# A change to a kernel

A Trainium2 kernel in raw Bass. Each change is traced through the code before it is run; then its result is given, and at the end why.

## The inputs

From the reference program:

~~~python
D_MODEL = 1024
BATCH = 1
SEQ = 256
DEPTH = 2
GDN_HEADS = 4
GDN_DK = 128
GDN_DV = 128
CONV_WIDTH = 4
GDN_CHUNK = 64
ATT_HEADS = 4
ATT_DH = 128
IDX_HEADS = 4
IDX_DH = 64
TOPK_MAX = 256
Q_BLOCK = 128
GLA_HEADS = 4
GLA_DK = D_MODEL // 2 // GLA_HEADS
GLA_DV = D_MODEL // GLA_HEADS
GLA_RANK = 16
GLA_TAU = 16.0
GLA_CHUNK = 64
N_GROUPS = 4
EXPERTS_PER_GROUP = 8
N_EXPERTS = N_GROUPS * EXPERTS_PER_GROUP
TOP_K_EXPERTS = 2
D_EXPERT = 512
MOE_BLOCK = 128
ROPE_THETA = 10000.0
EPS = 1e-6
GDN_QK = GDN_HEADS * GDN_DK
GDN_V = GDN_HEADS * GDN_DV
ATT_W = ATT_HEADS * ATT_DH
EVEN_SPLITS = [GDN_QK, GDN_QK, GDN_V, GDN_V, GDN_HEADS, GDN_HEADS,
               ATT_W, ATT_W, ATT_W, IDX_HEADS * IDX_DH, IDX_DH, IDX_HEADS]
EVEN_IN = int(sum(EVEN_SPLITS))
EVEN_MIX = GDN_V + ATT_W
ODD_SPLITS = [GLA_HEADS * GLA_DK, GLA_HEADS * GLA_DK, GLA_HEADS * GLA_DV,
              GLA_HEADS * GLA_DV, GLA_RANK]
ODD_IN = int(sum(ODD_SPLITS))
ODD_MIX = GLA_HEADS * GLA_DV
def setup_inputs(seed=0):
    out = dict(first_inputs(seed))
    for name, value in second_inputs(seed + 1).items():
        if name != "x":
            out[name + "_2"] = value
    return out
def setup_inputs(seed=0):
    import zlib
    import numpy as np
    out = dict(_drawn_inputs(seed))
    spreads = {}
    factors = {'norm_mix': 2.814,
     'gdn_dt_bias': 8.0,
     'gdn_out_norm': 6.363,
     'gla_b_gate2': 3.718,
     'gla_out_norm': 8.0,
     'router_group_b': 8.0,
     'router_exp_b': 5.638,
     'b_gate_2': 8.0,
     'b_forget_2': 64.0,
     'mla_q_norm_2': 8.0,
     'mla_kv_norm_2': 8.0,
     'conv_b_2': 5.904,
     'conv_ln_g_2': 7.117,
     'conv_ln_b_2': 8.0,
     'b_router_group_2': 8.0,
     'b_router_expert_2': 7.271}
    for name, (base, spread) in spreads.items():
        noise = np.random.default_rng([zlib.crc32(name.encode()), seed]).standard_normal(out[name].shape)
        drawn = base * np.exp(spread * noise) if base else spread * noise
        out[name] = jnp.asarray(drawn.astype(out[name].dtype))
    for name, factor in factors.items():
        out[name] = (out[name] * factor).astype(out[name].dtype)
    return out
~~~

## The kernel

This version passes the check below. Parts that the changes do not touch are left out, as marked.

~~~python
from contextlib import ExitStack
import concourse.bass as bass
import concourse.mybir as mybir
import numpy as np
ALU = mybir.AluOpType
ACT = mybir.ActivationFunctionType
F32 = mybir.dt.float32
I32 = mybir.dt.int32
U32 = mybir.dt.uint32
AX = mybir.AxisListType
P = 128
D = 1024
KD = D // P
S = 256
NT = S // P
H = 4
CH = 64
NCH = S // CH
# ... lines 19 to 23 left out
NR = 6
SLOT = 4096
# ... lines 26 to 34 left out
EARLY = ("ones", "small", "quarters", "inv", "c", "norm_mix0", "ada_b0")
# ... lines 36 to 88 left out
def rows(v):
# ... lines 90 to 121 left out
class Engine:
# ... lines 123 to 128 left out
    def skip(self, name, n=1):
        base, k = self.seen.setdefault(name, (0, 0))
        self.seen[name] = (base, k + n)
    def due(self, name, n=1):
        if self.loops:
            assert name in self.loops[-1][0] or n == 0, f"{name} in a loop"
        self.skip(name, n)
        return self.value(name)
    def enter(self, i, per, start=0):
# ... lines 138 to 142 left out
        self.loops.append((per, saved))
    def leave(self, passes):
        per, saved = self.loops.pop()
        for name, k in per.items():
# ... lines 147 to 150 left out
dve_step act_step
inputs_in constants_in moment_ready glr_ready x_ready scaled_ready unit_done lin_read silu_c ada_copied ada_columns ada_read
sq_ready sum_ready rstd_ready norm_ready root_ready var_ready
table_arg table_ready conv_done conv_silu rot_ready rope_ready dots_ready relu_ready keep_ready
logits_ready max_ready exp_ready probs_ready turned turned_read attn_ready attn_read
# ... lines 156 to 162 stand in the diff
starts_ready slots_ready sorted_done sorted_even sorted_odd gathered xg_ready silu_ready hid_ready hid_turned hidT_ready results_ready gated_ready gated_turned gatedT_ready sum_done
mla_norm sb_pre sb_soft sb_rev sb_prob
fox_gate fox_cum fox_row convg_ready gate_read
branch_read gts_read gts_ready fill_read
stored
""".split()
def build(nc, a, vec_at, vec_w, dense_at, out):
    ctx = ExitStack()
    with ctx:
        slab_words = NR * SLOT + vec_w + 2 * KD * S + 2 * S + 18517
        slab = ctx.enter_context(nc.sbuf_tensor("slab", [P, slab_words], F32))
        psum = ctx.enter_context(nc.psum_tensor("psum", [P, 8, 512], F32))
        sems = {n: ctx.enter_context(nc.semaphore(n)) for n in SIGNALS}
# ... lines 176 to 178 left out
        for s in range(NR):
            sems[f"slot{s}"] = ctx.enter_context(nc.semaphore(f"slot{s}"))
        def view(at, *dims):
            n = int(np.prod(dims))
            assert 0 <= at and at + n <= slab_words, (at, dims, slab_words)
            v = slab[:, at:at + n]
            if len(dims) == 2:
                v = v.rearrange("p (a b) -> p a b", a=dims[0])
            if len(dims) == 3:
                v = v.rearrange("p (a b c) -> p a b c", a=dims[0], b=dims[1])
            return v
        ring = view(0, NR, SLOT)
        VEC = NR * SLOT
# ... lines 192 to 200 left out
        def v(name, *dims):
            at, n = vec_at[name]
            return view(VEC + at, *(dims or (n,)))
        ident, ones = v("ident"), v("ones")
        small = v("small")
        EPS6, EPS5, ONE, LQ, ZERO = (small[:, j:j + 1] for j in range(5))
        def banks(b, n, *dims):
            r = psum[:, b:b + n, :].rearrange("p a b -> p (a b)")
            m = int(np.prod(dims))
            r = r[:, 0:m]
            if len(dims) == 2:
                r = r.rearrange("p (a b) -> p a b", a=dims[0])
            if len(dims) == 3:
                r = r.rearrange("p (a b c) -> p a b c", a=dims[0], b=dims[1])
            return r
# ... lines 216 to 219 left out
        mm = nc.tensor.matmul
        V, A = nc.vector, nc.scalar
# ... lines 222 to 250 left out
        def _(sp):
            early = max(sum(vec_at[n]) for n in EARLY)
            sp.dma_start(vec[:, 0:early], a["vec"][:, 0:early]).then_inc(sems["inputs_in"], 16)
            sp.dma_start(xT.rearrange("p k n -> p (k n)"), a["xT"]).then_inc(sems["inputs_in"], 16)
            at = [0, 0, [None] * NR]
            def fill(f, free):
# ... lines 257 to 259 left out
                src, n = f
                sp.dma_start(ring[:, s, 0:n], src[:, 0:n]).then_inc(sems[f"slot{s}"], 16)
# ... lines 262 to 279 left out
            for l in range(2):
                if l == 0:
                    phase(ada1, ADA_FREE, ADA_FIRST)
                    phase(even_fills[0:2], EVEN_FREE[0:2], 0)
                    sp.dma_start(vec[:, early:], a["vec"][:, early:]).then_inc(sems["constants_in"], 16)
# ... lines 285 to 311 left out
        def accumulate(out_ap, pairs):
            for n, (lhs, rhs) in enumerate(pairs):
                ins = mm(out_ap, lhs, rhs, start=(n == 0), stop=(n == len(pairs) - 1), skip_group_check=True)
            return ins
        class Units:
# ... lines 317 to 323 left out
            def bank(self):
# ... lines 325 to 329 left out
        def pe_features(u, s, src, c0, first=None, width=512):
# ... lines 331 to 339 left out
        def pe_tokens(u, s, src, c0, n, tile, k=KD):
# ... lines 341 to 343 left out
        def act_unit(q, b, dst, func=ACT.Copy, n=512, shape=None, **kw):
            q.e.wait_ge(sems["unit_done"], q.due("unit_done"))
            src = psum[:, b % 4, 0:n]
            if shape is not None:
                src = src.rearrange("p (a b) -> p a b", a=shape)
            return A.activation(dst, src, func, **kw).then_inc(sems["lin_read"], 1)
        NSQ = view(A0 + 3200, KD, S)
        def act_squares(q, dst, wait=True):
            for b in range(KD // 2):
# ... lines 353 to 355 left out
                A.activation(dst[:, c, :], xT[:, c, :], ACT.Square, scale=D ** -0.5).then_inc(sems["sq_ready"], 1)
            act_root_table(q)
        def pe_square_sum(q, sq, bank, mean=False):
            for k in range(KD):
                if k % 2 == 0:
                    q.e.wait_ge(sems["sq_ready"], q.due("sq_ready"))
# ... lines 362 to 364 left out
            ins.then_inc(sems["moment_ready"], 1)
        def act_root_table(q):
            A.activation(ROOT, ONE, ACT.Sqrt)
        def act_root(q, dst, src):
            q.e.wait_ge(sems["moment_ready"], q.due("moment_ready"))
            A.activation(dst, src, ACT.Sqrt, bias=EPS6).then_inc(sems["root_ready"], 1)
        def dve_norm(q, gain, dst, done):
            q.e.wait_ge(sems["root_ready"], q.due("root_ready"))
            q.skip("moment_ready")
            V.reciprocal(rstd[:, 0, :], rstd[:, 0, :]).then_inc(sems["dve_step"], 1)
            q.e.wait_ge(sems["dve_step"], q.due("dve_step"))
# ... lines 376 to 395 left out
        def act_ada_rows(q, j, bank):
            q.e.wait_ge(sems["unit_done"], q.due("unit_done"))
            A.activation(ada_rows[:, j % 2, :], psum[:, bank, :], ACT.Copy).then_inc(sems["ada_copied"], 1)
# ... lines 399 to 428 left out
        def dve_ada(q, l, steps, first, last):
            q.e.wait_ge(sems["ada_read"], q.due("ada_read", steps))
            V.tensor_tensor(modc[:, first:last], mod_raw[:, l, first:last], v(f"ada_b{l}")[:, first:last], ALU.add).then_inc(sems["dve_step"], 1)
            q.e.wait_ge(sems["dve_step"], q.due("dve_step"))
        def dve_coef(q, half, gain):
            V.scalar_tensor_tensor(out=coef, in0=modc[:, 24 * half + 8:24 * half + 16], scalar=1.0, in1=gain,
                                   op0=ALU.add, op1=ALU.mult).then_inc(sems["dve_step"], 1)
            q.e.wait_ge(sems["dve_step"], q.due("dve_step"))
# ... lines 437 to 452 left out
            V.tensor_tensor(w, w, along(gain, NG + E), ALU.mult).then_inc(sems["dve_step"], 1)
            q.e.wait_ge(sems["dve_step"], q.due("dve_step"))
            V.tensor_reduce(sums[:, 0, :], tmp.rearrange("p k n -> p n k"), AX.X, ALU.add)
            V.tensor_reduce(sums[:, 1, :], w.rearrange("p k n -> p n k"), AX.X, ALU.add).then_inc(sems["weights_pre"], 1)
        def pe_router_weights(q, at, bank):
            q.e.wait_ge(sems["weights_pre"], q.due("weights_pre"))
            mm(psum[:, bank, 0:72], ones, view(at + 288, 72), start=True, stop=True).then_inc(sems["weights_sum"], 1)
# ... lines 460 to 467 left out
        def pe_turn_tokens(q, m, b, turn_banks, rbank):
# ... lines 469 to 477 left out
            for k in (2 * b, 2 * b + 1):
                ins = mm(psum[0:NG + E, rbank, 0:S], w[:, k, :], xT[:, k, :], start=(k == 0), stop=(k == KD - 1),
                         skip_group_check=True)
# ... lines 481 to 486 left out
                ins.then_inc(sems["router_turned"], 1)
# ... lines 488 to 492 left out
        def dve_token_scales(q, m):
            q.e.wait_ge(sems["dve_step"], q.due("dve_step"))
            for t in range(NT):
                ins = V.bn_aggr(spread[:, t, :], stats[:, t].rearrange("p a b -> p (a b)"))
            ins.then_inc(sems["dve_step"], 1)
            q.e.wait_ge(sems["dve_step"], q.due("dve_step"))
            mean, var = spread[:, :, 0], spread[:, :, 1]
            if m < 2:
                V.tensor_tensor(power, mean, mean, ALU.mult).then_inc(sems["dve_step"], 1)
                q.e.wait_ge(sems["dve_step"], q.due("dve_step"))
# ... lines 503 to 508 left out
                ins.then_inc(sems["dve_step"], 1)
                q.e.wait_ge(sems["dve_step"], q.due("dve_step"))
                ins = V.scalar_tensor_tensor(out=nmean, in0=mean, scalar=-1.0, in1=invs, op0=ALU.mult, op1=ALU.mult)
            ins.then_inc(sems["scale_ready"], 1)
            q.e.wait_ge(sems["scale_ready"], q.due("scale_ready"))
        def act_token_scales(q, m, turn_banks, rbank):
            q.skip("x_ready", 4)
# ... lines 516 to 518 left out
            A.activation(raw[0:NG + E, :], psum[0:NG + E, rbank, 0:S], ACT.Copy).then_inc(sems["router_read"], 1)
            q.e.wait_ge(sems["spread_ready"], q.due("spread_ready"))
            A.activation(power, power, ACT.Sqrt, bias=EPS6 if m < 2 else EPS5).then_inc(sems["spread_root"], 1)
            q.e.wait_ge(sems["scale_ready"], q.due("scale_ready"))
            q.e.wait_ge(sems["tokens_turned"], q.due("tokens_turned", 4))
            for t in range(NT):
                for n in range(2):
                    ins = A.activation(xN[:, t, 512 * n:512 * n + 512].rearrange("p (a b) -> p a b", a=2),
# ... lines 527 to 544 stand in the diff
                            pe_router_weights(q, weights_at, turn_banks[2])
                        else:
                            pe_turn_tokens(q, m, n - 1, turn_banks, out_banks[0])
            pe_turn_tokens(q, m, 3, turn_banks, out_banks[0])
        def dve_residual(q, m, out_banks, turn_banks):
            gate0 = 16
            for b, bank in enumerate(out_banks):
                q.e.wait_ge(sems["unit_done"], q.due("unit_done"))
                if m < 2:
                    for j in range(2):
                        k = 2 * b + j
                        ins = V.scalar_tensor_tensor(out=xT[:, k, :], in0=psum[:, bank, S * j:S * j + S],
# ... lines 557 to 566 left out
            dve_token_stats(q, 3, turn_banks).then_inc(sems["dve_step"], 1)
            dve_token_scales(q, m)
        class Attention:
# ... lines 570 to 584 left out
                                       op0=ALU.mult, op1=op).then_inc(sems["dve_step"], 1)
                q.e.wait_ge(sems["dve_step"], q.due("dve_step"))
# ... lines 587 to 593 left out
            def dve_probs(self, q, t):
                q.e.wait_ge(sems["exp_ready"], q.due("exp_ready"))
                V.reciprocal(self.sums[:, t, :], self.sums[:, t, :]).then_inc(sems["dve_step"], 1)
                q.e.wait_ge(sems["dve_step"], q.due("dve_step"))
                V.tensor_tensor(self.lg[:, t], self.lg[:, t], along(self.sums[:, t, :], S), ALU.mult)\
                    .then_inc(sems["probs_ready"], 1)
            def pe_turn(self, q):
                turned = banks(self.turn, 3, H, 3, P)
# ... lines 602 to 606 left out
                ins.then_inc(sems["turned"], 1)
            def act_turned(self, q):
                q.e.wait_ge(sems["turned"], q.due("turned"))
                A.activation(self.pT, banks(self.turn, 3, H, 3, P), ACT.Copy).then_inc(sems["turned_read"], 1)
            def pe_values(self, q, v_of, out_of):
                q.e.wait_ge(sems["turned_read"], q.due("turned_read"))
                for j in range(H):
                    h = self.order[j]
                    o = out_of(h)
                    mm(o, v_of(h, 0), self.pT[:, j, 0:2, :].rearrange("p a b -> p (a b)"), start=True, stop=False,
                       skip_group_check=True)
# ... lines 618 to 626 left out
        zs = view(A0 + 6180, H, S)
        mix = view(A0 + 7204, KD, S)
        ada_rows = view(A0 + 7204, 2, 512)
        R0 = A0 + 9252
# ... lines 631 to 641 left out
            V.tensor_copy(tab_f, tab_pos).then_inc(sems["dve_step"], 1)
            q.e.wait_ge(sems["dve_step"], q.due("dve_step"))
            for j, pos in ((0, 0), (1, 0), (2, 1)):
                V.tensor_scalar(tab_r, tab_f[:, pos, :], inv[:, j:j + 1], None, ALU.mult).then_inc(sems["dve_step"], 1)
                q.e.wait_ge(sems["dve_step"], q.due("dve_step"))
                V.tensor_scalar(tab_k, tab_r, 1.0 / TWO_PI, ROUND, ALU.mult, ALU.add).then_inc(sems["dve_step"], 1)
                q.e.wait_ge(sems["dve_step"], q.due("dve_step"))
                V.tensor_scalar(tab_k, tab_k, ROUND, None, ALU.subtract).then_inc(sems["dve_step"], 1)
                q.e.wait_ge(sems["dve_step"], q.due("dve_step"))
                V.scalar_tensor_tensor(out=tab_r, in0=tab_k, scalar=-C1, in1=tab_r, op0=ALU.mult, op1=ALU.add).then_inc(sems["dve_step"], 1)
                q.e.wait_ge(sems["dve_step"], q.due("dve_step"))
                V.scalar_tensor_tensor(out=tab_r, in0=tab_k, scalar=-C2, in1=tab_r, op0=ALU.mult, op1=ALU.add).then_inc(sems["dve_step"], 1)
                q.e.wait_ge(sems["dve_step"], q.due("dve_step"))
                V.tensor_scalar(tab_arg[:, j, 0, :], tab_r, PI, -PI, ALU.min, ALU.max)
                V.tensor_scalar(tab_r, tab_r, np.pi / 2, None, ALU.add).then_inc(sems["dve_step"], 1)
                q.e.wait_ge(sems["dve_step"], q.due("dve_step"))
                V.tensor_scalar(tab_k, tab_r, PI, -TWO_PI, ALU.is_gt, ALU.mult).then_inc(sems["dve_step"], 1)
                q.e.wait_ge(sems["dve_step"], q.due("dve_step"))
                V.tensor_tensor(tab_r, tab_r, tab_k, ALU.add).then_inc(sems["dve_step"], 1)
                q.e.wait_ge(sems["dve_step"], q.due("dve_step"))
                ins = V.tensor_scalar(tab_arg[:, j, 1, :], tab_r, PI, -PI, ALU.min, ALU.max)
                if j < 2:
                    ins.then_inc(sems["dve_step"], 1)
                    q.e.wait_ge(sems["dve_step"], q.due("dve_step"))
# ... lines 666 to 740 left out
                    ins.then_inc(sems["dve_step"], 1)
                    q.e.wait_ge(sems["dve_step"], q.due("dve_step"))
# ... lines 743 to 764 left out
                V.tensor_tensor(x, x, over(c, n), ALU.mult).then_inc(sems["dve_step"], 1)
                q.e.wait_ge(sems["dve_step"], q.due("dve_step"))
                ins = V.tensor_tensor(x, x, t1[:, 0:n, :], ALU.add)
                if n > 1:
                    ins.then_inc(sems["dve_step"], 1)
                    q.e.wait_ge(sems["dve_step"], q.due("dve_step"))
# ... lines 771 to 790 left out
                    V.tensor_scalar(score, relu[:, n, :], w, None, ALU.mult).then_inc(sems["dve_step"], 1)
                    q.e.wait_ge(sems["dve_step"], q.due("dve_step"))
                else:
                    V.scalar_tensor_tensor(out=score, in0=relu[:, n, :], scalar=w, in1=score,
                                           op0=ALU.mult, op1=ALU.add).then_inc(sems["dve_step"], 1)
                    q.e.wait_ge(sems["dve_step"], q.due("dve_step"))
# ... lines 797 to 802 left out
                V.max(best, work).then_inc(sems["dve_step"], 1)
                q.e.wait_ge(sems["dve_step"], q.due("dve_step"))
                V.match_replace(work, best, work, TAKEN).then_inc(sems["dve_step"], 1)
                q.e.wait_ge(sems["dve_step"], q.due("dve_step"))
            V.tensor_scalar(keep[:, t, :], work, (NEG + TAKEN) / 2, OFF, ALU.is_gt, ALU.mult).then_inc(sems["dve_step"], 1)
            q.e.wait_ge(sems["dve_step"], q.due("dve_step"))
# ... lines 809 to 835 left out
                dve_keep(q, t).then_inc(sems["dve_step"], 1)
                q.e.wait_ge(sems["dve_step"], q.due("dve_step"))
# ... lines 838 to 848 left out
        osq = view(R0 + 3072, 2 * H, S)
# ... lines 850 to 864 left out
            A.activation(nsq, cv[:, 0:8, :], ACT.Square).then_inc(sems["sq_ready"], 1)
        def pe_delta_norm(q):
            q.e.wait_ge(sems["sq_ready"], q.due("sq_ready"))
# ... lines 868 to 880 left out
            q.e.wait_ge(sems["dve_step"], q.due("dve_step"))
            V.scalar_tensor_tensor(out=g2, in0=g1, scalar=-1.0, in1=g1, op0=ALU.mult, op1=ALU.max).then_inc(sems["dve_step"], 1)
            q.e.wait_ge(sems["dve_step"], q.due("dve_step"))
            V.tensor_scalar(g1, g1, 0.0, None, ALU.max).then_inc(sems["gate_pre"], 1)
        def act_gates(q):
            q.e.wait_ge(sems["gate_pre"], q.due("gate_pre"))
            A.activation(beta, beta, ACT.Sigmoid)
            A.activation(g3, g2, ACT.Exp, scale=-1.0).then_inc(sems["act_step"], 1)
# ... lines 889 to 893 left out
            V.tensor_tensor(g1, g1, g3, ALU.add).then_inc(sems["dve_step"], 1)
            q.e.wait_ge(sems["dve_step"], q.due("dve_step"))
# ... lines 896 to 1036 left out
        def dve_inverse(q):
# ... lines 1038 to 1045 left out
            V.tensor_tensor(Pt, over(ident, TH), Lt, ALU.subtract).then_inc(sems["tri_read"], 1)
# ... lines 1047 to 1070 left out
        def pe_delta_scan(q):
            q.e.wait_ge(sems["state_ready"], q.due("state_ready"))
            for c in range(NCH):
# ... lines 1074 to 1082 left out
                for h in range(H):
                    o = banks(4, 2, H, S)[:, h, CH * c:CH * c + CH]
                    mm(o, Sst[:, h, :], cv[:, h, CH * c:CH * c + CH], start=True, stop=False, skip_group_check=True)
                    ins = mm(o, vnew[:, h, :], decT[:, t * H + h, CH * par:CH * par + CH], start=False, stop=True,
                             skip_group_check=True)
# ... lines 1088 to 1096 left out
        def dve_delta_scan(q):
# ... lines 1098 to 1100 left out
            for c in range(NCH):
# ... lines 1102 to 1106 left out
                if c < NCH - 1:
                    q.e.wait_ge(sems["dstate_ready"], q.due("dstate_ready"))
                    q.e.wait_ge(sems["scan_out"], q.due("scan_out"))
                    for h in range(H):
                        ins = V.scalar_tensor_tensor(
                            out=Sst[:, h, :], in0=Sst[:, h, :], scalar=egrow[:, h, CH * c + CH - 1:CH * c + CH],
                            in1=psum[:, 1, P * h:P * h + P], op0=ALU.mult, op1=ALU.add)
                    ins.then_inc(sems["state_ready"], 1)
# ... lines 1115 to 1139 stand in the diff
            pe_rope(q)
            pe_sparse(q)
            q.e.wait_ge(sems["attn_read"], q.due("attn_read"))
# ... lines 1143 to 1150 stand in the diff
            act_sparse(q)
            act_mats(q)
            act_delta_ada(q)
            act_delta_out(q)
            q.skip("unit_done", 4)
        def dve_even(q):
            q.e.wait_ge(sems["constants_in"], q.due("constants_in", 16))
            q.skip("unit_done", 17 + sum(ADA_STEPS))
# ... lines 1159 to 1181 left out
        eq, ek, eb, ed = (view(A0 + 9472 + 1024 * j, H, S) for j in range(4))
# ... lines 1183 to 1186 left out
        gsq = view(A0, KD, S)
# ... lines 1188 to 1220 left out
        def pe_gla_fill(q, n):
# ... lines 1222 to 1224 left out
            if j == 0 and c >= 2:
                q.e.wait_ge(sems["fill_read"], q.due("fill_read"))
# ... lines 1227 to 1230 left out
        def act_gla_fill(q, c):
            q.e.wait_ge(sems["unit_done"], q.due("unit_done"))
            A.activation(gr[:, 2 * c:2 * c + 2, :], banks(c % 2, 1, 2, S), ACT.Silu).then_inc(sems["fill_read"], 1)
        def dve_gla_gates(q):
# ... lines 1235 to 1240 left out
            V.scalar_tensor_tensor(out=eq, in0=la, scalar=-1.0, in1=la, op0=ALU.mult, op1=ALU.max).then_inc(sems["exp_arg"], 1)
            q.e.wait_ge(sems["exp_done"], q.due("exp_done"))
            V.scalar_tensor_tensor(out=ek, in0=la, scalar=0.0, in1=eq, op0=ALU.min, op1=ALU.subtract).then_inc(sems["dve_step"], 1)
# ... lines 1244 to 1249 left out
            mid, last = c[:, :, CH // 2 - 1], c[:, :, CH - 1]
            cut = 80.0 * TAU
            V.tensor_tensor(eq.rearrange("p h (c i) -> p (h c) i", i=CH), c, along(mid, CH), ALU.subtract).then_inc(sems["dve_step"], 1)
            q.e.wait_ge(sems["dve_step"], q.due("dve_step"))
            V.tensor_tensor(ed.rearrange("p h (c i) -> p (h c) i", i=CH), c, along(last, CH), ALU.subtract)
            V.tensor_scalar(eq, eq, cut, -cut, ALU.min, ALU.max).then_inc(sems["dve_step"], 1)
            q.e.wait_ge(sems["dve_step"], q.due("dve_step"))
            V.tensor_copy(ebl, last).then_inc(sems["exp_arg"], 1)
        def act_gla_gates(q):
            q.e.wait_ge(sems["exp_arg"], q.due("exp_arg"))
            A.activation(eq, eq, ACT.Exp, scale=-1.0).then_inc(sems["act_step"], 1)
            q.e.wait_ge(sems["act_step"], q.due("act_step"))
            A.activation(eq, eq, ACT.Ln, bias=ONE).then_inc(sems["exp_done"], 1)
        def act_gla_gates2(q):
# ... lines 1264 to 1267 left out
            A.activation(ebl, ebl, ACT.Exp, scale=1.0 / TAU).then_inc(sems["act_step"], 1)
            q.e.wait_ge(sems["act_step"], q.due("act_step"))
            A.activation(eq, eq, ACT.Exp, scale=1.0 / TAU).then_inc(sems["exp_done"], 1)
# ... lines 1271 to 1297 left out
        def pe_gla_scan(q):
            q.e.wait_ge(sems["att_read"], q.due("att_read"))
            outs = banks(4, 4, 2 * H, S)
            for c in range(NCH):
# ... lines 1302 to 1308 left out
                for h in range(H):
                    for i in range(2):
                        o = outs[:, 2 * h + i, CH * c:CH * c + CH]
                        mm(o, gS[:, h, P * i:P * i + P], eb[:, h, CH * c:CH * c + CH], start=True, stop=False, skip_group_check=True)
                        ins = mm(o, gv[:, t, S * h + P * i:S * h + P * i + P], att[:, par, t * H + h, :], start=False, stop=True,
                                 skip_group_check=True)
                ins.then_inc(sems["scan_out"], 1)
                pe_gla_fill(q, c)
            pe_gla_fill(q, NCH)
        def dve_gla_scan(q):
            for c in range(NCH - 1):
                q.e.wait_ge(sems["dstate_ready"], q.due("dstate_ready"))
                q.e.wait_ge(sems["scan_out"], q.due("scan_out"))
                for h in range(H):
                    ins = V.scalar_tensor_tensor(out=gS[:, h, :], in0=gS[:, h, :], scalar=ebl[:, NCH * h + c:NCH * h + c + 1],
                                                 in1=psum[:, 2 + h // 2, S * (h % 2):S * (h % 2) + S], op0=ALU.mult, op1=ALU.add)
                ins.then_inc(sems["state_ready"], 1)
            q.skip("dstate_ready")
            q.skip("scan_out")
# ... lines 1328 to 1373 stand in the diff
            act_gla_out(q)
            q.skip("unit_done", 4)
        def dve_gla(q):
            q.skip("unit_done", 13)
            dve_gla_gates(q)
            dve_gla_qk(q)
            q.skip("lin_read", 4)
# ... lines 1381 to 1385 left out
            dve_router_weights2(q, 1, GLA_TURN[2])
            dve_residual(q, 1, GLA_OUT, GLA_TURN)
# ... lines 1388 to 1426 left out
        def pe_ranks(q, rbank):
            q.e.wait_ge(sems["route_done"], q.due("route_done"))
            mm(psum[:, rbank, 128:192], v("cum"), chosen.rearrange("p a b -> p (a b)"), start=True, stop=False,
               skip_group_check=True)
            mm(psum[:, rbank, 160:224], ones, over(chosen[:, 0, :], NT), start=False, stop=False, skip_group_check=True)
            mm(psum[:, rbank, 192:224], ones, chosen[:, 1, :], start=False, stop=True, skip_group_check=True)\
                .then_inc(sems["ranks_ready"], 1)
        def dve_route(q, m, rbank):
# ... lines 1435 to 1475 left out
            V.tensor_tensor(rank, psum[:, rbank, 128:192].rearrange("p (t e) -> p t e", t=NT), chosen, ALU.mult).then_inc(sems["dve_step"], 1)
# ... lines 1477 to 1480 left out
            ins.then_inc(sems["place_ready"], 1)
            q.e.wait_ge(sems["place_ready"], q.due("place_ready"))
            V.tensor_reduce(most, counts, AX.X, ALU.max)
            V.tensor_tensor_scan(starts_f, ones[:, 0:E], counts, 0.0, ALU.mult, ALU.add).then_inc(sems["dve_step"], 1)
# ... lines 1485 to 1503 left out
        def dve_route2(q):
# ... lines 1505 to 1519 left out
            V.reciprocal(den, den).then_inc(sems["dve_step"], 1)
# ... lines 1521 to 1530 left out
        def pe_clear(which):
            for b in which:
                mm(psum[:, b, :], v("zeros"), v("causal"), start=True, stop=False, skip_group_check=True)
        def pe_gather(q):
            for k in range(KD):
# ... lines 1536 to 1542 stand in the diff
                if k >= 2:
                    read = "sorted_odd" if k % 2 else "sorted_even"
                    q.e.wait_ge(sems[read], q.due(read))
                accumulate(psum[:, 2 + k % 2, :],
                           [(xN[:, t, P * k:P * k + P], order[:, 0, t, :]) for t in range(NT)])\
# ... lines 1548 to 1550 left out
        def act_sort(q, m):
            gain, shift = gains(m)
            for k in range(0, KD, 2):
                q.e.wait_ge(sems["sorted_done"], q.due("sorted_done", 1 + (k > 0)))
                A.activation(xs[:, k, 0:2 * S], psum[:, 2, :], ACT.Identity, scale=gain[:, k:k + 1], bias=shift[:, k:k + 1])\
                    .then_inc(sems["sorted_even"], 1)
            q.skip("sorted_done")
# ... lines 1558 to 1573 left out
        def pe_pair(q, kind, first, sort):
# ... lines 1575 to 1609 left out
            for half in range(2):
                for f in range(fc):
                    for e in range(2):
                        row = f if kind == 1 else 2 * e + f
                        ins = mm(psum[CAP * e:CAP * e + CAP, 2 + half, :], hidT[:, f, CAP * e:CAP * e + CAP],
                                 sl(down[e], 4)[:, row, 512 * half:512 * half + 512], start=(f == 0), stop=(f == fc - 1),
                                 skip_group_check=True)
            ins.then_inc(sems["unit_done"], 1)
            q.e.wait_ge(sems["gated_ready"], q.due("gated_ready"))
            for t in range(NT):
                ins = nc.tensor.transpose(psum[:, 1, P * t:P * t + P], gated[:, t].rearrange("p a b -> p (a b)"), ident)
            ins.then_inc(sems["gated_turned"], 1)
# ... lines 1622 to 1633 stand in the diff
        def window(e, at):
            first = e.value_load(starts[0:1, at:at + 1] if isinstance(at, int) else starts[0:1, bass.ds(at, 1)],
                                 min_val=0, max_val=2 * S)
            return xs[:, :, bass.ds(first, CAP)]
        def act_pair(q, kind, ahead, sort=None):
# ... lines 1639 to 1641 left out
            if sort is not None:
# ... lines 1643 to 1645 left out
            if ahead is not None:
# ... lines 1647 to 1673 left out
        def pe_experts(q, kind, passes):
            n = PAIRS[kind]
            per = {f"slot{(q.slot + j) % NR}": 16 for j in range(NR)}
# ... lines 1677 to 1685 left out
        def pe_finish(q, m):
# ... lines 1687 to 1698 left out
            q.e.wait_ge(sems["scale_ready"], q.due("scale_ready"))
# ... lines 1700 to 1712 left out
        def dve_finish(q, m):
# ... lines 1714 to 1732 left out
            scale, centre = psum[:, 4, 0:S], psum[:, 4, S:2 * S]
# ... lines 1734 to 1738 left out
            else:
                for b in range(4):
                    x = xT[:, 2 * b:2 * b + 2, :]
                    V.tensor_tensor(x, x, over(scale, 2), ALU.mult).then_inc(sems["dve_step"], 1)
# ... lines 1743 to 1785 left out
        def pe_over(pe, m, src, fc, gates_turned, results_read):
            with pe.If(pe.value_load(flags[0:1, m:m + 1]) > CAP):
                pe.wait_ge(sems["gatedT_ready"], gates_turned)
                pe.wait_ge(sems["results_ready"], results_read)
                mm(psum[:, 0, 0:P], v("zeros"), ident, start=True, stop=True).then_inc(over_sem(m, "used"), 1)
# ... lines 1791 to 1843 left out
        def pool_over(pool, m, w, fc):
            group = 2 if fc == 4 else 4
            pool.wait_ge(sems["starts_ready"], m + 1)
            with pool.If(pool.value_load(flags[0:1, m:m + 1]) > CAP):
                with pool.Fori(0, E // group) as i:
                    for g in range(group):
                        for f in range(fc):
                            pool.wait_ge(over_sem(m, "used"), i * (group * fc) + (g * fc + f + 1))
                            for j in range(2):
                                if fc == 4:
                                    src = w[i, 2 * j + g].rearrange("p (k n) -> p k n", k=KD)[:, :, P * f:P * f + P]
                                else:
                                    src = w[i, 3 * (g // 2) + g % 2].rearrange("p (k n) -> p k n", k=KD)[:, :, 256 * j + P * f:256 * j + P * f + P]
# ... lines 1857 to 1875 stand in the diff
            if m >= 2:
                q.e.wait_ge(sems["norm_ready"], q.due("norm_ready", KD))
            pe_over(q.e, m, src, 4 if kind == 1 else 2, q.value("gatedT_ready") + 1, q.value("results_ready") + 2)
            pe_finish(q, m)
        def act_moe(q, m, kind, turn_banks, rbank):
            act_token_scales(q, m, turn_banks, rbank)
# ... lines 1882 to 1928 left out
        def pe_mix2_in(q, l):
# ... lines 1930 to 1947 left out
            q.e.wait_ge(sems["sq_ready"], q.due("sq_ready"))
            accumulate(psum[:, 7, 0:S], [(ones, mla_sq[:, k, :]) for k in range(2)])
            mm(psum[:, 7, S:2 * S], ones, mla_sq[:, 2, :], start=True, stop=True).then_inc(sems["sum_ready"], 1)
# ... lines 1951 to 1978 left out
        def act_mix2_in(q):
# ... lines 1980 to 1985 left out
            A.activation(mla_sq[:, 2, :], psum[:, 3, 0:S], ACT.Square).then_inc(sems["sq_ready"], 1)
# ... lines 1987 to 1994 left out
            A.activation(stat[:, 1, :], psum[:, 7, S:2 * S], ACT.Ln, bias=EPS5, scale=1.0 / 128).then_inc(sems["act_step"], 1)
            q.e.wait_ge(sems["act_step"], q.due("act_step"))
            A.activation(stat, stat, ACT.Exp, scale=-0.5, bias=ZERO).then_inc(sems["rstd_ready"], 1)
# ... lines 1998 to 2025 left out
        def pe_fill_read(q):
            q.e.wait_ge(sems["fill_read"], q.due("fill_read", q.unread))
            q.unread = 0
        def act_fill(q, l, n, bank):
# ... lines 2030 to 2036 left out
            ins.then_inc(sems["fill_read"], 1)
# ... lines 2038 to 2071 left out
        def pe_sums(q, src, sq, n, bank):
            q.e.wait_ge(sems["sq_ready"], q.due("sq_ready"))
            accumulate(psum[:, bank, S:2 * S], [(ones, src[:, k, :]) for k in range(n)])
            accumulate(psum[:, bank, 0:S], [(ones, sq[:, k, :]) for k in range(n)]).then_inc(sems["moment_ready"], 1)
        def dve_variance(q, n, total, squares):
            q.e.wait_ge(sems["moment_ready"], q.due("moment_ready"))
# ... lines 2078 to 2082 left out
        def act_deviation(q):
            q.e.wait_ge(sems["var_ready"], q.due("var_ready"))
            A.activation(stat[:, 1, :], stat[:, 1, :], ACT.Sqrt, bias=EPS5).then_inc(sems["root_ready"], 1)
        def dve_centre(q, x, n):
            V.tensor_tensor(x, x, over(stat[:, 0, :], n), ALU.subtract).then_inc(sems["dve_step"], 1)
            q.e.wait_ge(sems["dve_step"], q.due("dve_step"))
            q.e.wait_ge(sems["root_ready"], q.due("root_ready"))
            V.reciprocal(stat[:, 1, :], stat[:, 1, :]).then_inc(sems["dve_step"], 1)
# ... lines 2091 to 2231 left out
        def pe_merge(q, l):
            q.e.wait_ge(sems["branch_read"], q.due("branch_read"))
            late = [slot(q), slot(q)]
# ... lines 2235 to 2329 left out
        def _(pe):
# ... lines 2331 to 2348 left out
        def _(act):
# ... lines 2350 to 2372 left out
        def _(dve):
# ... lines 2374 to 2396 left out
        def _(pool):
# ... lines 2398 to 2438 left out
def kernel(**inputs):
# ... lines 2440 to 2443 left out
    vec_at, at = {}, 0
# ... lines 2445 to 2464 left out
~~~

## The check

Each version is built for the chip and then run in the instruction-level simulator with its race detector on. The run must end, and the outputs must be finite and agree with the reference within bounds. A version can fail by a data race, a semaphore race, a deadlock, NaN or inf, wrong values, a read of memory that it has not written, or a refusal by the build. The simulator fills memory that was never written with NaN and refuses most reads of bytes that still belong to an earlier tile. The race detector takes semaphore waits and drains, with what follows from them, as order. Queue order serves between TensorE's matmuls and transposes, except in the row-tile case below; on another engine it does not order a compute instruction's write after an earlier compute instruction's read, whatever the distance. It also counts as data races, when nothing orders them, two engines on one PSUM bank and 32-partition quadrant, reads included; two matmuls from different row tiles of one tiling mode into one bank and quadrant; and two Pool instructions in which different Q7 cores both read or both write the same 16 partitions, the cores being counted from each operand's start partition. A wait on an engine's compute instruction covers its earlier compute instructions. Most reads of SBUF or PSUM bytes last written under another tensor's name are refused, padding included.

## Change 1, to the kernel above

~~~diff
--- before.py
+++ after.py
@@ -156,7 +156,7 @@
 norms_read gates_ready gate_pre cums_ready decay_pre decay_ready qk_ready qkn_ready
 mats_ready scales_ready tri_ready tri_read kv_ready kv_read
 state_ready wstate_ready vnew_ready dstate_ready scan_out
-mix_ready
+mix_ready heads_squared heads_scaled heads_spread
 exp_arg exp_done gq_ready att_ready att_read
 weights_pre weights_sum weights_ready spread_ready spread_root scale_ready rows_ready rows_read
 router_ready router_read router_turned route_pre route_exp route_done tokens_turned tokens_ready ranks_ready place_ready
@@ -527,18 +527,22 @@
                                        banks(turn_banks[2 * n], 2, 2, 512)[:, :, S * t:S * t + S], ACT.Identity,
                                        scale=invs[:, t:t + 1], bias=nmean[:, t:t + 1] if m >= 2 else ZERO)
             ins.then_inc(sems["tokens_ready"], 1)
-        def pe_out(q, m, src, early, late, out_banks, turn_banks, weights_at):
+        def pe_out(q, m, src, early, late, out_banks, turn_banks, weights_at, scales=None):
             w = [slot(q), slot(q)]
             for part in (early, late):
                 if part is late:
                     q.e.wait_ge(sems["mix_ready"], q.due("mix_ready"))
                 for n, b in enumerate(out_banks):
+                    if part is early and n == 2 and m == 1:
+                        q.e.wait_ge(sems["fill_read"], q.due("fill_read", 2))
                     for j in range(2):
                         c0 = P * (2 * (n % 2) + j)
                         for k in part:
                             ins = mm(psum[:, b, S * j:S * j + S], sl(w[n // 2], KD)[:, k, c0:c0 + P], src[:, k, :],
                                      start=(part is early and j == 0 and k == early[0]),
                                      stop=(part is late and j == 1 and k == late[-1]), skip_group_check=True)
+                    if part is early and n == 0 and scales is not None:
+                        pe_head_rows(q, scales)
                     if part is late:
                         ins.then_inc(sems["unit_done"], 1)
                         if n == 0:
@@ -1115,25 +1119,35 @@
             q.skip("dstate_ready")
             q.skip("scan_out")
             q.skip("state_ready", NCH - 1)
+        def pe_head_sums(q, sq, per):
+            q.e.wait_ge(sems["heads_squared"], q.due("heads_squared"))
+            for i in range(per):
+                for h in range(H):
+                    ins = mm(psum[32 * h:32 * h + 32, 2, 0:S], ones[:, 0:32], sq[:, per * h + i, :],
+                             start=(i == 0), stop=(i == per - 1), skip_group_check=True)
+            ins.then_inc(sems["moment_ready"], 1)
+        def pe_head_rows(q, scales):
+            q.e.wait_ge(sems["heads_scaled"], q.due("heads_scaled"))
+            for h in range(H):
+                ins = mm(banks(2, 2, H, S)[:, h, :], ident[:, 32 * h:32 * h + 1].broadcast_to([P, P]), scales, start=True, stop=True)
+            ins.then_inc(sems["heads_spread"], 1)
+        def dve_head_scales(q, scales):
+            q.e.wait_ge(sems["root_ready"], q.due("root_ready"))
+            q.skip("moment_ready")
+            V.reciprocal(scales, scales).then_inc(sems["heads_scaled"], 1)
         def act_delta_out(q):
             q.e.wait_ge(sems["scan_out"], q.due("scan_out", NCH))
-            A.activation(osq[:, 0:H, :], banks(4, 2, H, S), ACT.Square, scale=P ** -0.5).then_inc(sems["sq_ready"], 1)
+            A.activation(osq[:, 0:H, :], banks(4, 2, H, S), ACT.Square, scale=P ** -0.5).then_inc(sems["heads_squared"], 1)
             act_root_table(q)
-            act_root(q, osq[:, H:, :], banks(2, 2, H, S))
-        def pe_delta_out(q):
-            q.e.wait_ge(sems["sq_ready"], q.due("sq_ready"))
-            for j in range(2):
-                ins = mm(psum[:, 2 + j, :], ones, osq[:, 2 * j:2 * j + 2, :].rearrange("p a b -> p (a b)"), start=True, stop=True)
-            ins.then_inc(sems["moment_ready"], 1)
+            act_root(q, osq[:, H, :], psum[:, 2, 0:S])
         def dve_delta_out(q):
-            q.e.wait_ge(sems["root_ready"], q.due("root_ready"))
-            q.skip("moment_ready")
-            V.reciprocal(osq[:, H:, :], osq[:, H:, :]).then_inc(sems["dve_step"], 1)
-            q.e.wait_ge(sems["dve_step"], q.due("dve_step"))
-            V.tensor_tensor(mix[:, 0:H, :], banks(4, 2, H, S), osq[:, H:, :], ALU.mult).then_inc(sems["dve_step"], 1)
-            q.e.wait_ge(sems["dve_step"], q.due("dve_step"))
-            V.scalar_tensor_tensor(out=mix[:, 0:H, :], in0=mix[:, 0:H, :], scalar=v("gdn_norm"), in1=zs,
-                                   op0=ALU.mult, op1=ALU.mult).then_inc(sems["mix_ready"], 1)
+            q.e.wait_ge(sems["heads_squared"], q.due("heads_squared"))
+            V.scalar_tensor_tensor(out=mix[:, 0:H, :], in0=banks(4, 2, H, S), scalar=v("gdn_norm"), in1=zs,
+                                   op0=ALU.mult, op1=ALU.mult).then_inc(sems["dve_step"], 1)
+            dve_head_scales(q, osq[:, H, :])
+            q.e.wait_ge(sems["dve_step"], q.due("dve_step"))
+            q.e.wait_ge(sems["heads_spread"], q.due("heads_spread"))
+            V.tensor_tensor(mix[:, 0:H, :], mix[:, 0:H, :], banks(2, 2, H, S), ALU.mult).then_inc(sems["mix_ready"], 1)
         EVEN_OUT, EVEN_TURN = (7, 6, 0, 1), (2, 3, 4, 5)
         def pe_even(q):
             pe_even_in(q)
@@ -1143,8 +1157,8 @@
             pe_qk(q)
             pe_inverse(q)
             pe_delta_scan(q)
-            pe_delta_out(q)
-            pe_out(q, 0, mix, range(H, KD), range(H), EVEN_OUT, EVEN_TURN, R0)
+            pe_head_sums(q, osq, 1)
+            pe_out(q, 0, mix, range(H, KD), range(H), EVEN_OUT, EVEN_TURN, R0, osq[:, H, :])
         def act_even(q):
             q.e.wait_ge(sems["constants_in"], q.due("constants_in", 16))
             act_even_in(q)
@@ -1328,46 +1342,46 @@
         def act_gla_out(q):
             act_gla_fill(q, 0)
             q.e.wait_ge(sems["scan_out"], q.due("scan_out", NCH))
-            A.activation(gsq, banks(4, 4, 2 * H, S), ACT.Square, scale=S ** -0.5).then_inc(sems["sq_ready"], 1)
+            A.activation(gsq, banks(4, 4, 2 * H, S), ACT.Square, scale=S ** -0.5).then_inc(sems["heads_squared"], 1)
             act_gla_fill(q, 1)
             act_root_table(q)
-            act_root(q, eq, banks(2, 2, H, S))
+            act_root(q, eq[:, 0, :], psum[:, 2, 0:S])
             for h in range(2, H):
                 act_gla_fill(q, h)
             q.skip("fill_read", H)
         def pe_gla_out(q):
-            q.e.wait_ge(sems["sq_ready"], q.due("sq_ready"))
-            for h in range(H):
-                ins = accumulate(banks(2, 2, H, S)[:, h, :], [(ones, gsq[:, 2 * h + i, :]) for i in range(2)])
-            ins.then_inc(sems["moment_ready"], 1)
+            pe_head_sums(q, gsq, 2)
             for n in range(NCH + 1, 2 * H):
                 pe_gla_fill(q, n)
+                if n == NCH + 1:
+                    pe_head_rows(q, eq[:, 0, :])
         def dve_gla_out(q):
-            q.e.wait_ge(sems["root_ready"], q.due("root_ready"))
-            q.skip("moment_ready")
-            V.reciprocal(eq, eq).then_inc(sems["dve_step"], 1)
-            q.e.wait_ge(sems["dve_step"], q.due("dve_step"))
+            q.e.wait_ge(sems["heads_squared"], q.due("heads_squared"))
             m = gmix.rearrange("p (h i) s -> p h i s", i=2)
             r = gr.rearrange("p (h i) s -> p h i s", i=2)
             o = banks(4, 4, 2 * H, S).rearrange("p (h i) s -> p h i s", i=2)
-            V.tensor_tensor(m[:, :, 0, :], o[:, :, 0, :], eq, ALU.mult)
-            V.tensor_tensor(m[:, :, 1, :], o[:, :, 1, :], eq, ALU.mult).then_inc(sems["dve_step"], 1)
-            q.e.wait_ge(sems["dve_step"], q.due("dve_step"))
+            rows = banks(2, 2, H, S)
             for h in (0, 2):
                 q.e.wait_ge(sems["fill_read"], q.due("fill_read", 2))
                 for i in range(2):
-                    x = m[:, h:h + 2, i, :]
-                    ins = V.scalar_tensor_tensor(out=x, in0=x, scalar=v("gla_norm")[:, i:i + 1], in1=r[:, h:h + 2, i, :],
-                                                 op0=ALU.mult, op1=ALU.mult)
+                    ins = V.scalar_tensor_tensor(out=m[:, h:h + 2, i, :], in0=o[:, h:h + 2, i, :], scalar=v("gla_norm")[:, i:i + 1],
+                                                 in1=r[:, h:h + 2, i, :], op0=ALU.mult, op1=ALU.mult)
+                ins.then_inc(sems["dve_step"], 1)
+                if h == 0:
+                    dve_head_scales(q, eq[:, 0, :])
+                q.e.wait_ge(sems["dve_step"], q.due("dve_step"))
+                if h == 0:
+                    q.e.wait_ge(sems["heads_spread"], q.due("heads_spread"))
+                for i in range(2):
+                    ins = V.tensor_tensor(m[:, h:h + 2, i, :], m[:, h:h + 2, i, :], rows[:, h:h + 2, :], ALU.mult)
                 ins.then_inc(sems["mix_ready"], 1)
-        GLA_OUT, GLA_TURN = (2, 3, 4, 5), (0, 1, 6, 7)
+        GLA_OUT, GLA_TURN = (4, 5, 0, 1), (2, 3, 6, 7)
         def pe_gla(q):
             pe_gla_in(q)
             pe_gla_att(q)
             pe_gla_scan(q)
             pe_gla_out(q)
             q.e.wait_ge(sems["mix_ready"], q.due("mix_ready"))
-            q.e.wait_ge(sems["fill_read"], q.due("fill_read", 2))
             pe_out(q, 1, gmix, range(H), range(H, KD), GLA_OUT, GLA_TURN, A0)
         def act_gla(q):
             act_gla_in(q)
@@ -1536,7 +1550,8 @@
                 ins = accumulate(banks(2, 2, KD, P)[:, k, :],
                                  [(xN[:, t, P * k:P * k + P], place[:, t].rearrange("p a b -> p (a b)"))
                                   for t in range(NT)])
-            ins.then_inc(sems["gathered"], 1)
+                if k % 4 == 3:
+                    ins.then_inc(sems["gathered"], 1)
         def pe_sort(q):
             q.e.wait_ge(sems["slots_ready"], q.due("slots_ready"))
             for k in range(KD):
@@ -1622,12 +1637,13 @@
         def act_gathered(q, m):
             gain, shift = gains(m)
             q.e.wait_ge(sems["gathered"], q.due("gathered"))
+            q.skip("gathered")
             for k in range(KD // 2):
                 ins = A.activation(xg[:, k, :], banks(2, 1, 4, P)[:, k, :], ACT.Identity, scale=gain[:, k:k + 1], bias=shift[:, k:k + 1])
             ins.then_inc(sems["xg_ready"], 1)
         def dve_gathered(q, m):
             gain, shift = gains(m)
-            q.e.wait_ge(sems["gathered"], q.due("gathered"))
+            q.e.wait_ge(sems["gathered"], q.due("gathered", 2))
             for k in range(KD // 2, KD):
                 ins = V.tensor_scalar(xg[:, k, :], banks(3, 1, 4, P)[:, k - 4, :], gain[:, k:k + 1], shift[:, k:k + 1], ALU.mult, ALU.add)
             ins.then_inc(sems["xg_ready"], 1)
@@ -1857,19 +1873,30 @@
                                 pool.dma_start(over_w13[:, j], src).then_inc(over_sem(m, "loaded"), 16)
                             down, row = (4 + g, f) if fc == 4 else (3 * (g // 2) + 2, 2 * (g % 2) + f)
                             pool.dma_start(over_w2, w[i, down, :, D * row:D * row + D]).then_inc(over_sem(m, "loaded"), 16)
+        def pe_warm(bank, n):
+            for _ in range(n):
+                mm(psum[:, bank, :], ident, view(VEC + vec_at["cum64"][0], 512), start=True, stop=True, skip_group_check=True)
+        CLEARS = (((6,), (4, 5), (), (7,)), ((5,), (6, 7), (), (4,)), ((), (4, 5), (6, 7), ()))
         def pe_moe(q, m, src, kind, rbank):
-            q.skip("scale_ready")
-            pe_ranks(q, rbank)
-            q.e.wait_ge(sems["tokens_ready"], q.due("tokens_ready"))
-            q.e.wait_ge(sems["place_ready"], q.due("place_ready"))
-            pe_gather(q)
-            pe_clear((4, 5, 6, 7))
+            at_once, turned, ranked, last = CLEARS[min(m, 2)]
+            if m < 2:
+                q.skip("scale_ready")
+            pe_clear(at_once)
             if m >= 2:
+                q.e.wait_ge(sems["scale_ready"], q.due("scale_ready"))
                 for n in range(2):
                     for t in range(NT):
                         col = spread[:, t, 0:1] if n == 0 else invs[:, t:t + 1]
                         ins = mm(psum[:, 1, S * n + P * t:S * n + P * t + P], col.broadcast_to([P, P]), ident, start=True, stop=True)
                 ins.then_inc(sems["rows_ready"], 1)
+            pe_warm((1, 1, 3)[min(m, 2)], 3)
+            q.e.wait_ge(sems["tokens_ready"], q.due("tokens_ready"))
+            pe_clear(turned)
+            pe_ranks(q, rbank)
+            pe_clear(ranked)
+            q.e.wait_ge(sems["place_ready"], q.due("place_ready"))
+            pe_gather(q)
+            pe_clear(last)
             q.e.wait_ge(sems["xg_ready"], q.due("xg_ready", 2))
             pe_experts(q, kind, PASSES[kind])
             q.e.wait_ge(sems["starts_ready"], q.due("starts_ready"))
~~~

### Trace

1. The hunks in order.
 - Three semaphores are added: `heads_squared`, `heads_scaled`, `heads_spread`.
 - `pe_out` takes `scales`, waits `fill_read` at n==2 for m==1, and calls `pe_head_rows` after n==0.
 - The delta output uses a 32-partition sum per head in bank 2, then spreads rows over banks 2 and 3. DVE multiplies gain and `zs` first.
 - `pe_even` passes `osq[:, H, :]`.
 - The GLA output gets the same scheme with `eq[:, 0, :]`. `GLA_OUT` becomes (4,5,0,1) and `GLA_TURN` (2,3,6,7).
 - `gathered` rises twice per gather, and its two waiters change.
 - `pe_moe` reorders clears, rows, warm matmuls, ranks and gather.

2. Head sums, values. For h=0, 1, 3 the output is `psum[0:32]`, `psum[32:64]`, `psum[96:128]` of bank 2, columns 0:256, with lhs `ones[:, 0:32]` and rhs `sq[:, h, :]`. K=128 and M=32, so these are column tiles of one full row span. The Trainium skill on TensorE allows output starts 0/32/64/96. Each first matmul has start=True in its own quadrant, and the PSUM page clears bits by bank × quadrant, so no head disturbs another. In GLA, per=2: i=0 opens all four quadrants, i=1 adds `sq[:, 2h+1, :]`. All 128 partitions are written before the Sqrt reads them.

3. Row spread. `ident[:, 32h:32h+1].broadcast_to([P, P])` as lhs gives out[p,n] = scales[32h,n], which is head h's value. Heads 0,1 land in bank 2 and heads 2,3 in bank 3. Does this overwrite bank 2 while ACT reads the sums? PE waits `heads_scaled`, raised by the reciprocal after `root_ready`, which ACT raises on finishing the read. Closed.

4. Even DVE path. DVE waits `heads_squared` before reading banks 4,5, so ACT's Square of them is complete. PE meanwhile writes 2, then 7; after `heads_scaled` it writes the rows in 2 and 3, then 6, 0, 1. The product lands in `mix`; DVE waits `dve_step` and `heads_spread`, then multiplies by banks 2,3. Only one PSUM tensor input stands in each instruction. `mix_ready` comes after all these reads, and late `pe_out` only then touches turn banks 2 to 5. The result is o·gain·zs·rstd, the same product.

5. Does the earlier write of `mix[:, 0:H, :]` hit `ada_rows`? Both start at A0+7204 and cover 1024 words. ACT's row copies are in `act_delta_ada`, ahead of `act_delta_out`, so `heads_squared` covers them. PE's reads must be ordered too: `heads_squared` follows `scan_out` NCH. Any read after the last `scan_out` would need ACT to have waited on `ada_columns`. The body of `act_delta_ada` is left out. `dve_ada` waits `ada_read` and reads `mod_raw`, which fits such a round trip inside ACT, but no printed line proves it. This stays a modest risk.

6. GLA handshakes, fills n=0..7 with c=n//2. The scan issues 0..4; n=4 waits `fill_read` 1 from ACT fill 0. Head sums wait `heads_squared`. ACT then does fill 1, whose units 2,3 were issued in the scan. DVE waits `fill_read` 2, writes two products, then waits `root_ready`; ACT's root waits only `moment_ready`. The reciprocal raises `heads_scaled`. PE has issued n=5 and spreads rows; n=6 waits `fill_read` 2, n=7 follows. DVE's second trip waits `fill_read` 4, after ACT fills 2 and 3. No cycle.

7. GLA banks. Head h is in bank 4+h. The first `mix_ready` follows reads of banks 4,5 and rows in bank 2. Early `pe_out` n=0,1 writes 4,5 while DVE may read 6,7,3: disjoint. At n=2 it needs bank 0; PE's `fill_read` count is 2 from the fills plus `due(..., 2)` = 4, so all ACT reads of 0,1 are done. The late part waits the second `mix_ready`, freeing 2,3,6,7 for turning; `turn_banks[2]`=6 for router weights is free too. `banks(turn_banks[2n],2,...)` needs adjacent pairs: 2,3 and 6,7. Good.

8. Does DVE's earlier write of `gmix` overlap `gsq`, which PE now reads at the same time? `gsq` is A0..A0+2048; `gmix`'s address is in a line left out. The deciding line is absent and no overlap is printed. Fill 4 may also be in flight, but fills 5..7 were already concurrent with `gmix` writes in the old order. Sources of the scan are covered by `scan_out`.

9. DVE hazards in GLA. The second STT raises `dve_step` after both; a wait on it covers the first. The reciprocal stands between and `heads_spread` follows from it. Trip h=2 waits its own `dve_step`. The local `rows` shadows the module function only in this function, which calls none. Closed.

10. Gather. k=3 and k=7 raise `gathered`, two per call. ACT waits base+1 and skips one; DVE waits base+2. Bank 2 holds k 0..3, complete at the first; PE then writes bank 3 only. Both counters advance by 2, and PE alone increments. Sound.

11. `pe_moe`, m=0: out (7,6,0,1), turn (2,3,4,5). Clear 6 and warm 1 follow `pe_turn_tokens` for b=3, whose `x_ready` wait, in lines left out, is matched by ACT's `skip("x_ready", 4)`. 4,5 clear after `tokens_ready`; that signal follows `scale_ready`, so DVE statistics are covered. Bank 7 is cleared after `place_ready`, past the rank read. m=1: clear 5, warm 1, then 6,7, last 4. The same logic fits with bank 4 for routing.

12. m≥2: rows in bank 1 now precede `tokens_ready`, and warm uses bank 3. If turn banks held 1 or 3 this would collide with ACT. Their tuple is left out; the `CLEARS` entry with nothing at once and 4,5 / 6,7 later fits turn banks 4..7. `spread` and `invs` are complete by `scale_ready`, now waited instead of skipped, so the count is unchanged. Ranks wait `route_done`, which depends on no rank; no deadlock appears.

13. Warm operand: 512 words from `cum64` inside `vec`. `view` asserts the slab bound; whether the words after `cum64` are all constants is left out. The outputs are overwritten by start=True matmuls.

14. Forecast: every printed handshake closes. The riskiest new access is PE writing banks 4,5 during the second DVE trip, closed by the first `mix_ready`. The residue is hidden placement: `gmix` against `gsq`, and the PE reads of `ada_rows`. A pass is expected, with a data race as the alternative.

Verdict before the run: it passes the check (chance of passing: 77 in 100).

### Result

The version passed the check. It also gave the right result on a Trainium2 chip.

## Why change 1 passed

A near version failed with a data race:

~~~text
PsumBankConflict: PSUM bank conflict (core 0): DVE READ(psum) and the earlier PE WRITE(psum) both use PSUM bank 4, partitions 0-31, and nothing orders them: the earlier instruction is PE instruction #2365 and engine DVE is only synchronized with PE instructions through #2364.
Prior Instruction I-2380 :  PE Matmult out=[dt.float32@psum_set+2048:[[4096, 128], [1, 512]]] in=[dt.float32@slab_set+26313:[[53173, 128], [1, 512]], dt.float32@slab_set+27337:[[53173, 128], [1, 128]]] start_tensor_calc=True stop_tensor_calc=False tile_size=(128, 128) tile_position=(0, 0) 
[cut]
~~~

From that version to this one:

~~~diff
--- before.py
+++ after.py
@@ -1877,5 +1877,5 @@
             for _ in range(n):
                 mm(psum[:, bank, :], ident, view(VEC + vec_at["cum64"][0], 512), start=True, stop=True, skip_group_check=True)
-        CLEARS = (((6,), (4, 5), (), (7,)), ((4, 5), (6, 7), (), ()), ((), (4, 5), (6, 7), ()))
+        CLEARS = (((6,), (4, 5), (), (7,)), ((5,), (6, 7), (), (4,)), ((), (4, 5), (6, 7), ()))
         def pe_moe(q, m, src, kind, rbank):
             at_once, turned, ranked, last = CLEARS[min(m, 2)]
@@ -1890,5 +1890,5 @@
                         ins = mm(psum[:, 1, S * n + P * t:S * n + P * t + P], col.broadcast_to([P, P]), ident, start=True, stop=True)
                 ins.then_inc(sems["rows_ready"], 1)
-            pe_warm((1, 3, 3)[min(m, 2)], 3)
+            pe_warm((1, 1, 3)[min(m, 2)], 3)
             q.e.wait_ge(sems["tokens_ready"], q.due("tokens_ready"))
             pe_clear(turned)
~~~

The easiest place to break is the clearing of bank 4 at m=1. `GLA_OUT` is now `(4, 5, 0, 1)`, and `pe_out` passes `out_banks[0]` to `pe_turn_tokens` as the router bank, so bank 4 serves routing. DVE later multiplies `psum[:, rbank, 128:192]` by `chosen` and only afterwards raises `place_ready`. This version puts 4 in the last group, and `pe_clear(last)` follows the `place_ready` wait. That wait covers DVE's earlier reads. Bank 7 gets the same place at m=0.

The near version had `(4, 5)` in the first group, so `pe_clear(at_once)` wrote bank 4 before any wait in `pe_moe`. The message's PE write fits that clear: offset 2048 is 4 × 512 words, with 512 columns, start true and stop false. It states that DVE is synchronized with PE only through #2364, one short of #2365. The DVE read is not named; it is likely a router read of that bank. The deciding rule comes from the check and the message: two engines on one bank and quadrant need an order. The PSUM page calls such an overlap a hardware error.

The other changed line moves the m=1 warm matmuls from bank 3 to bank 1. Bank 3 is in `GLA_TURN`, which ACT reads before raising `tokens_ready`, so that was likely a second conflict. It was not run separately.

The trace in hindsight. The forecast was right. Step 11 decided it: "Bank 7 is cleared after `place_ready`, past the rank read", and the same for bank 4 at m=1. It treats m=1 in one short sentence and does not say why warm bank 1 is right where bank 3 would not be. 

The pass settles in the simulator the doubts over `gmix` against `gsq` (step 8), the `ada_rows` reads (step 5) and the words after `cum64` (step 13). Those steps rested on left-out lines, as did the `x_ready` wait in step 11 and the m≥2 turn banks in step 12, which were guessed from `CLEARS`. Step 14 named banks 4 and 5 under the second DVE trip as the riskiest access, not the clear of the router bank.

To carry over. When PSUM clears or filler matmuls are moved ahead of waits and the bank tuples change too, list for each layer the last reader of every bank, the router bank included, and check that a wait on that reader precedes the early write.
